# A change to a kernel

A Trainium2 kernel in Tile. Each change is traced through the code before it is run; then its result is given, and at the end why.

## The inputs

From the reference program:

~~~python
D_MODEL = 1024
BATCH = 1
SEQ = 256
DEPTH = 2
HEAD_DIM = 64
N_FOX = 6
N_DSA = 5
N_SB = 5
N_IDX_HEADS = 8
IDX_DIM = 64
TOPK_MAX = 256
N_MEM = 256
N_CA_HEADS = 4
CA_HEAD_DIM = 128
D_FF = 2816
ROPE_THETA = 10000.0
Q_BLOCK = 128
NORM_EPS = 1e-6
N_BRANCH = 3
HALF_STEP = 0.5
FGATE_BIAS_OFFSET = 3.0
FOX_W = N_FOX * HEAD_DIM
DSA_W = N_DSA * HEAD_DIM
SB_W = N_SB * HEAD_DIM
CA_W = N_CA_HEADS * CA_HEAD_DIM
IN_SPLITS = (3 * FOX_W, N_FOX, 3 * DSA_W, N_IDX_HEADS * IDX_DIM, IDX_DIM, N_IDX_HEADS, 3 * SB_W, N_BRANCH * D_MODEL)
D_IN = 3 * FOX_W + N_FOX + 3 * DSA_W + N_IDX_HEADS * IDX_DIM + IDX_DIM + N_IDX_HEADS + 3 * SB_W + N_BRANCH * D_MODEL
kernel_name = 'hybrid_fox_dsa_stickbreak_macaron_trunk'
_drawn_inputs = setup_inputs
def setup_inputs(seed: int = 0) -> dict:
    key = jax.random.key(seed)
    ks = jax.random.split(key, 24)
    f32 = jnp.float32
    def dense(k, shape):
        return jax.random.normal(k, shape, f32) * (shape[-2] ** -0.5)
    def gain(k, shape):
        return 1.0 + 0.02 * jax.random.normal(k, shape, f32)
    return {
        'x': jax.random.normal(ks[0], (BATCH, SEQ, D_MODEL), f32),
        'mem': jax.random.normal(ks[1], (BATCH, N_MEM, D_MODEL), f32),
        'positions': jnp.broadcast_to(jnp.arange(SEQ, dtype=jnp.int32), (BATCH, SEQ)),
        'ffn1_norm': gain(ks[2], (DEPTH, D_MODEL)),
        'ffn1_w_gu': dense(ks[3], (DEPTH, D_MODEL, 2 * D_FF)),
        'ffn1_w_down': dense(ks[4], (DEPTH, D_FF, D_MODEL)),
        'mix_norm': gain(ks[5], (DEPTH, D_MODEL)),
        'w_in': dense(ks[6], (DEPTH, D_MODEL, D_IN)),
        'b_fgate': FGATE_BIAS_OFFSET + 0.1 * jax.random.normal(ks[7], (DEPTH, N_FOX), f32),
        'w_fox_out': dense(ks[8], (DEPTH, FOX_W, D_MODEL)),
        'w_dsa_out': dense(ks[9], (DEPTH, DSA_W, D_MODEL)),
        'w_sb_out': dense(ks[10], (DEPTH, SB_W, D_MODEL)),
        'w_out': dense(ks[11], (DEPTH, D_MODEL, D_MODEL)),
        'ca_norm': gain(ks[12], (DEPTH, D_MODEL)),
        'mem_norm': gain(ks[13], (DEPTH, D_MODEL)),
        'ca_w_q': dense(ks[14], (DEPTH, D_MODEL, CA_W)),
        'ca_w_kv': dense(ks[15], (DEPTH, D_MODEL, 2 * CA_W)),
        'ca_w_o': dense(ks[16], (DEPTH, CA_W, D_MODEL)),
        'ffn2_norm': gain(ks[17], (DEPTH, D_MODEL)),
        'ffn2_w_gu': dense(ks[18], (DEPTH, D_MODEL, 2 * D_FF)),
        'ffn2_w_down': dense(ks[19], (DEPTH, D_FF, D_MODEL)),
        'final_norm': gain(ks[20], (D_MODEL,)),
    }
def setup_inputs(seed=0):
    import zlib
    import numpy as np
    out = dict(_drawn_inputs(seed))
    spreads = {}
    factors = {'ffn1_norm': 2.901,
     'b_fgate': 33.328,
     'ca_norm': 8.0,
     'mem_norm': 8.0,
     'ffn2_norm': 4.002,
     'final_norm': 8.746}
    for name, (base, spread) in spreads.items():
        noise = np.random.default_rng([zlib.crc32(name.encode()), seed]).standard_normal(out[name].shape)
        drawn = base * np.exp(spread * noise) if base else spread * noise
        out[name] = __import__('jax').numpy.asarray(drawn.astype(out[name].dtype))
    for name, factor in factors.items():
        out[name] = (out[name] * factor).astype(out[name].dtype)
    return out
~~~

## The kernel

This version passes the check below.

~~~python
from contextlib import ExitStack
import numpy as np
import concourse.bass as bass
import concourse.tile as tile
from concourse import mybir
from concourse._compat import with_exitstack
F32 = mybir.dt.float32
F32R = mybir.dt.float32r
I32 = mybir.dt.int32
AF = mybir.ActivationFunctionType
OP = mybir.AluOpType
AX = mybir.AxisListType
PSUM = bass.MemoryType.PSUM
L, D, S, FF, NM = 2, 1024, 256, 2816, 256
KD = D // 128
KF = FF // 128
NFOX, NDSA, NSB, NIDX, NCA = 6, 5, 5, 8, 4
FOX0, FOXF = 0, 1152
DSA0 = 1158
IQ0, IK0, IW0 = 2118, 2630, 2694
SB0 = 2702
G0 = 3662
NEG = -1.0e30
GONE = -3.0e38
EPS = 1e-6
@with_exitstack
def trunk(ctx: ExitStack, tc: tile.TileContext, x, mem, positions, ffn1_norm, ffn1_w_gu, ffn1_w_down,
          mix_norm, w_in, b_fgate, w_fox_out, w_dsa_out, w_sb_out, w_out, ca_norm, mem_norm, ca_w_q,
          ca_w_kv, ca_w_o, ffn2_norm, ffn2_w_gu, ffn2_w_down, final_norm, inv_freq, out):
    nc = tc.nc
    PE, ACT, DVE, POOL, SP = nc.tensor, nc.scalar, nc.vector, nc.gpsimd, nc.sync
    consts = ctx.enter_context(tc.tile_pool(name="consts", bufs=1))
    wts = ctx.enter_context(tc.tile_pool(name="wts", bufs=1))
    acts = ctx.enter_context(tc.tile_pool(name="acts", bufs=1))
    psum = ctx.enter_context(tc.tile_pool(name="psum", bufs=1, space=PSUM))
    def acc_ps():
        return psum.tile([128, 512], F32, name="acc", bufs=3)
    def qk_ps():
        return psum.tile([128, 512], F32, name="qk", bufs=2)
    def tr_ps():
        return psum.tile([128, 512], F32, name="tr", bufs=2)
    def o_ps():
        return psum.tile([128, 256], F32, name="ops", bufs=1)
    tabs = {"load": None, "ops": []}
    def table(name):
        with ExitStack() as es:
            for i in tabs["ops"]:
                es.enter_context(tc.issue_after(i.ins))
            tabs["load"] = ACT.preload_act_table_set(name)
        tabs["ops"] = []
    def tact(*a, **k):
        with tc.issue_after(tabs["load"].ins):
            i = ACT.activation(*a, **k)
        tabs["ops"].append(i)
    LNEXP, SILU, SIGM = "natural_log_exp_and_others", "silu_and_others", "sigmoid_and_others"
    table(LNEXP)
    share = {"pool": 0, "n": 0, "high": "ACT"}
    def groups(nk, per):
        n = -(-nk // per)
        base, r = divmod(nk, n)
        return [base + (i < r) for i in range(n)]
    def sub_split(lo, raw, h):
        share["n"] += 1
        eng = POOL if share["pool"] and share["n"] % share["pool"] == 0 else DVE
        eng.tensor_tensor(lo, raw, h.bitcast(F32), op=OP.subtract)
    def load_w(cols, first=None):
        n = sum(c.shape[1] for c in cols)
        rows = cols[0].shape[0]
        res = []
        k0 = 0
        for g in first or groups(-(-rows // 128), 2048 // n):
            full = min(g, rows // 128 - k0)
            rest = min(128, rows - (k0 + full) * 128) if full < g else 0
            raw = wts.tile([128, 2048], F32, name="wraw", bufs=3)
            rv = raw[:, :g * n].rearrange("p (k n) -> p k n", n=n)
            c0 = 0
            for c in cols:
                cs = slice(c0, c0 + c.shape[1])
                if full:
                    SP.dma_start(rv[:, :full, cs],
                                 c[k0 * 128:(k0 + full) * 128].rearrange("(k p) n -> p k n", p=128))
                if rest:
                    SP.dma_start(rv[:rest, full, cs], c[(k0 + full) * 128:])
                c0 += c.shape[1]
            k1 = 0
            for gg in groups(g, 1024 // n):
                h = wts.tile([128, 1024], F32R, name="wh", bufs=5)
                lo = wts.tile([128, 1024], F32R, name="wl", bufs=5)
                for p, a, b in ((128, k1, min(k1 + gg, full)), (rest, max(k1, full), k1 + gg)):
                    if b > a and p:
                        r = raw[:p, a * n:b * n]
                        o = slice((a - k1) * n, (b - k1) * n)
                        if share["high"] == "DVE":
                            DVE.tensor_copy(h[:p, o], r)
                        else:
                            ACT.activation(h[:p, o], r, AF.Copy)
                        sub_split(lo[:p, o], r, h[:p, o])
                for j in range(gg):
                    p = 128 if k1 + j < full else rest
                    res.append((h[:p, j * n:(j + 1) * n], lo[:p, j * n:(j + 1) * n]))
                k1 += gg
            k0 += g
        return res
    def mm3(ps, a, b, first, last):
        PE.matmul(ps, a[0], b[0], start=first, stop=False)
        PE.matmul(ps, a[0], b[1], start=False, stop=False)
        PE.matmul(ps, a[1], b[0], start=False, stop=last)
    def cols(w, s):
        return [v[:, s * 128:(s + 1) * 128] for v in w]
    def split(h, lo, src):
        ACT.activation(h, src, AF.Copy)
        DVE.tensor_tensor(lo, src, h.bitcast(F32), op=OP.subtract)
    def masked(t, fill, pattern, base, cm, cmp=OP.is_ge):
        POOL.affine_select(t, t, pattern=pattern, compare_op=cmp, fill=fill, base=base, channel_multiplier=cm)
    ones = consts.tile([128, 128], F32, name="ones")
    ident = consts.tile([128, 128], F32, name="ident")
    triones = consts.tile([128, 256], F32, name="triones")
    negu = consts.tile([128, 128], F32R, name="negu")
    negones = consts.tile([128, 128], F32R, name="negones")
    cmask = consts.tile([128, 384], F32, name="cmask")
    smask = consts.tile([128, 384], F32, name="smask")
    sel = consts.tile([128, NFOX, 128], F32R, name="sel")
    cneg = consts.tile([128, 256], F32R, name="cneg")
    gcol = consts.tile([128, 80], F32, name="gcol")
    cosf = consts.tile([128, 2, 64], F32, name="cosf")
    sinf = consts.tile([128, 2, 64], F32, name="sinf")
    bfg = consts.tile([128, L, NFOX], F32, name="bfg")
    xT = [consts.tile([128, S], F32, name=f"xT{k}") for k in range(KD)]
    xh = [consts.tile([128, S], F32R, name=f"xh{k}") for k in range(KD)]
    xl = [consts.tile([128, S], F32R, name=f"xl{k}") for k in range(KD)]
    xg = list(zip(xh, xl))
    def bcast(src, dims):
        return bass.AP(tensor=src.tensor, offset=src.offset, ap=[[0, 128]] + dims)
    def newton(r, ps, m, a, b):
        DVE.tensor_scalar(m, ps, 1.0 / D, EPS, op0=OP.mult, op1=OP.add)
        tact(a, m, AF.Ln)
        tact(b, a, AF.Exp, scale=-0.5)
        DVE.tensor_tensor(a, b, b, op=OP.mult)
        DVE.scalar_tensor_tensor(a, a, -0.5, m, op0=OP.mult, op1=OP.mult)
        DVE.scalar_tensor_tensor(r, a, 1.5, b, op0=OP.add, op1=OP.mult)
    def stats(sq):
        ps = tr_ps()
        PE.matmul(ps[:, :256], ones, sq, start=True, stop=True)
        for t in range(2):
            PE.matmul(ps[:, 256 + t:257 + t], sq[:, t * 128:(t + 1) * 128], ones[:, 0:1], start=True, stop=True)
        m = acts.tile([128, 258], F32, name="rs_m", bufs=1)
        a = acts.tile([128, 258], F32, name="rs_a", bufs=1)
        b = acts.tile([128, 258], F32, name="rs_b", bufs=1)
        r = acts.tile([128, 258], F32, name="rs_r", bufs=2)
        newton(r, ps[:, :258], m, a, b)
        return r
    sqacc = [None]
    def prep(k, src, h, lo, gi):
        scaled(k, src, h, lo, gi)
        square(k, src)
    def scaled(k, src, h, lo, gi):
        g = gcol[:, gi * 8 + k:gi * 8 + k + 1]
        ACT.activation(h, src, AF.Copy, scale=g)
        DVE.scalar_tensor_tensor(lo, src, g, h.bitcast(F32), op0=OP.mult, op1=OP.subtract)
    def square(k, src):
        sq = acts.tile([128, S], F32, name="sq", bufs=2)
        ACT.activation(sq, src, AF.Square)
        if k == 0:
            sqacc[0] = sq
        else:
            n = acts.tile([128, S], F32, name="sqa", bufs=2)
            POOL.tensor_tensor(n, sqacc[0], sq, op=OP.add)
            sqacc[0] = n
    GI = {"ffn1": 0, "mix": 2, "ca": 4, "ffn2": 6, "mem": 8}
    def rb2(r):
        return r[:, None, :256].to_broadcast([128, 2, 256])
    def transposed(src, k, bank=tr_ps):
        ps = bank()
        for j in range(2):
            for t in range(2):
                PE.transpose(ps[:, j * 256 + t * 128:j * 256 + (t + 1) * 128],
                             src[t][:, (k + j) * 128:(k + j + 1) * 128], ident)
        return ps
    POOL.memset(ident, 1.0)
    masked(ident, 0.0, [[-1, 128]], 0, 1, OP.is_equal)
    with tc.tile_pool(name="start", bufs=1) as st:
        xin = [st.tile([128, D], F32, name=f"xin{t}") for t in range(2)]
        gr = [st.tile([16 * n, 128], F32, name=f"gr{n}") for n in (1, 4)]
        for t in range(2):
            SP.dma_start(xin[t], x[0, t * 128:(t + 1) * 128, :])
        norms = (ffn1_norm, mix_norm, ca_norm, ffn2_norm, mem_norm)
        for i, nrm in enumerate(norms):
            ACT.dma_start(gr[0] if i == 0 else gr[1][(i - 1) * 16:i * 16, :],
                          nrm.rearrange("l (k p) -> (l k) p", p=128))
        ps = o_ps()
        PE.transpose(ps[:, :16], gr[0], ident[:16, :16])
        DVE.tensor_copy(gcol[:, :16], ps[:, :16])
        pss = [transposed(xin, k, (tr_ps, qk_ps)[k // 4]) for k in range(0, KD, 2)]
        xps = [p[:, j * 256:(j + 1) * 256] for p in pss for j in range(2)]
        for k in range(KD):
            scaled(k, xps[k], xh[k], xl[k], GI["ffn1"])
        for k in range(KD):
            DVE.tensor_copy(xT[k], xps[k])
            square(k, xT[k])
        ps = o_ps()
        PE.transpose(ps[:, :64], gr[1], ident[:64, :64])
        DVE.tensor_copy(gcol[:, 16:], ps[:, :64])
    POOL.memset(ones, 1.0)
    def late_constants(st):
        POOL.memset(triones, 1.0)
        masked(triones[:, :128], 0.0, [[1, 128]], 0, -1)
        POOL.memset(cmask, 0.0)
        POOL.memset(smask, 0.0)
        for c in (0, 256):
            masked(cmask[:, c:c + 128], NEG, [[-1, 128]], 0, 1)
            masked(smask[:, c:c + 128], NEG, [[1, 128]], -1, -1)
        selr = st.tile([128, NFOX, 128], F32, name="selr")
        selb = st.tile([128, NFOX, 128], F32, name="selb")
        for t, b in ((selr, 0), (selb, -32)):
            POOL.memset(t, 1.0)
            masked(t, 0.0, [[-1, NFOX], [0, 128]], b, 1, OP.is_equal)
        DVE.tensor_tensor(sel, selr, selb, op=OP.add)
        z = st.tile([128, 256], F32, name="zero")
        POOL.memset(z, 0.0)
        DVE.tensor_copy(cneg, z)
        n1 = st.tile([128, 128], F32, name="n1")
        POOL.memset(n1, -1.0)
        DVE.tensor_copy(negones, n1)
        n2 = st.tile([128, 128], F32, name="n2")
        POOL.memset(n2, -1.0)
        masked(n2, 0.0, [[-1, 128]], 0, 1)
        DVE.tensor_copy(negu, n2)
        pos = st.tile([128, 2], I32, name="pos")
        with nc.allow_non_contiguous_dma(reason="256 positions as columns"):
            POOL.dma_start(pos, positions.rearrange("o (t p) -> p (o t)", p=128))
        ifq = st.tile([128, 32], F32, name="ifq")
        POOL.dma_start(ifq, bcast(inv_freq, [[1, 32]]))
        POOL.dma_start(bfg, bcast(b_fgate, [[NFOX, L], [1, NFOX]]))
        posf = st.tile([128, 2], F32, name="posf")
        DVE.tensor_copy(posf, pos)
        ang = st.tile([128, 2, 32], F32, name="ang")
        for t in range(2):
            DVE.tensor_scalar(ang[:, t], ifq, posf[:, t:t + 1], None, op0=OP.mult)
        MAGIC = 12582912.0
        kk = st.tile([128, 2, 32], F32, name="kk")
        kh = st.tile([128, 2, 32], F32, name="kh")
        TWO_PI = 2.0 * np.pi
        DVE.tensor_scalar(kk, ang, float(np.float32(1.0 / TWO_PI)), MAGIC, op0=OP.mult, op1=OP.add)
        DVE.tensor_scalar(kk, kk, -MAGIC, None, op0=OP.add)
        DVE.tensor_scalar(kh, kk, 1.0 / 4096.0, MAGIC, op0=OP.mult, op1=OP.add)
        DVE.tensor_scalar(kh, kh, -MAGIC, 4096.0, op0=OP.add, op1=OP.mult)
        DVE.tensor_tensor(kk, kk, kh, op=OP.subtract)
        def cut(v, bits):
            u = 2.0 ** (np.floor(np.log2(v)) - bits + 1)
            return np.floor(v / u) * u
        c1 = 6.28125
        c2 = cut(TWO_PI - c1, 11)
        c3 = cut(TWO_PI - c1 - c2, 11)
        c4 = TWO_PI - c1 - c2 - c3
        for c in (c1, c2, c3, c4):
            for q in (kh, kk):
                DVE.scalar_tensor_tensor(ang, q, -float(np.float32(c)), ang, op0=OP.mult, op1=OP.add)
        PI_LO = 3.1415925
        HALF_PI = float(np.float32(np.pi / 2))
        DVE.tensor_scalar(kk, ang, HALF_PI, -float(np.float32(TWO_PI)), op0=OP.is_gt, op1=OP.mult)
        DVE.scalar_tensor_tensor(kk, ang, HALF_PI, kk, op0=OP.add, op1=OP.add)
        for dst, a in ((sinf, ang), (cosf, kk)):
            DVE.tensor_scalar(a, a, PI_LO, -PI_LO, op0=OP.min, op1=OP.max)
            tact(dst[:, :, 32:], a, AF.Sin)
        DVE.tensor_copy(cosf[:, :, :32], cosf[:, :, 32:])
        DVE.tensor_scalar(sinf[:, :, :32], sinf[:, :, 32:], -1.0, None, op0=OP.mult)
    def ffn(l, w_gu, w_down, next_gain):
        share["pool"] = 0
        first = next_gain == GI["mix"]
        r = stats(sqacc[0])
        table(SILU)
        with tc.tile_pool(name="ffn", bufs=1) as fp:
            hT = []
            for p in range(KF // 2):
                share["pool"] = 2 if first and p < 2 else 0
                wg = load_w([w_gu[l][:, p * 256:(p + 1) * 256]], (2, 2, 4) if first and p == 0 else None)
                wu = load_w([w_gu[l][:, FF + p * 256:FF + (p + 1) * 256]])
                for s in range(2):
                    ps = acc_ps()
                    for i, w in enumerate((wg, wu)):
                        for k in range(KD):
                            mm3(ps[:, i * 256:(i + 1) * 256], cols(w[k], s), xg[k], k == 0, k == KD - 1)
                    gu = fp.tile([128, 2, S], F32, name="gu", bufs=2)
                    DVE.tensor_tensor(gu, ps.rearrange("p (i n) -> p i n", i=2), rb2(r), op=OP.mult)
                    sg = fp.tile([128, S], F32, name="sg", bufs=2)
                    tact(sg, gu[:, 0], AF.Silu)
                    hm = fp.tile([128, S], F32, name="hm", bufs=2)
                    POOL.tensor_tensor(hm, sg, gu[:, 1], op=OP.mult)
                    f = 2 * p + s
                    h = fp.tile([128, S], F32R, name=f"hh{f}")
                    lo = fp.tile([128, S], F32R, name=f"hl{f}")
                    split(h, lo, hm)
                    hT.append((h, lo))
            if next_gain is None:
                return last_down(l, w_down, hT, fp)
            if first:
                late_constants(fp)
            for p in range(KD // 2):
                pss = [acc_ps() for _ in range(2)]
                k0 = 0
                for g in groups(KF, 8):
                    w = load_w([w_down[l][k0 * 128:(k0 + g) * 128, p * 256:(p + 1) * 256]])
                    for k in range(g):
                        for s in range(2):
                            mm3(pss[s][:, :256], cols(w[k], s), hT[k0 + k], k0 + k == 0, k0 + k == KF - 1)
                    k0 += g
                for s in range(2):
                    d = 2 * p + s
                    DVE.scalar_tensor_tensor(xT[d], pss[s][:, :256], 0.5, xT[d], op0=OP.mult, op1=OP.add)
                    prep(d, xT[d], xh[d], xl[d], next_gain)
    def last_down(l, w_down, hT, fp):
        table(LNEXP)
        xt = fp.tile([128, 2, D], F32, name="xtok")
        yt = fp.tile([128, 2, D], F32, name="ytok")
        gfin = fp.tile([128, D], F32, name="gfin")
        POOL.dma_start(gfin, bcast(final_norm, [[1, D]]))
        for t in range(2):
            for k in range(0, KD, 4):
                ps = tr_ps()
                for j in range(4):
                    PE.transpose(ps[:, j * 128:(j + 1) * 128], xT[k + j][:, t * 128:(t + 1) * 128], ident)
                ACT.activation(xt[:, t, k * 128:(k + 4) * 128], ps, AF.Copy)
        blocks = ((0, 512), (512, 256), (768, 256))
        ssq = fp.tile([128, 2, 3], F32, name="ssq")
        for i, (c0, n) in enumerate(blocks):
            pss = [acc_ps()[:, :n] for _ in range(2)]
            k0 = 0
            for g in groups(KF, 2048 // n):
                w = load_w([w_down[l][k0 * 128:(k0 + g) * 128, c0:c0 + n]])
                for k in range(g):
                    for t in range(2):
                        mm3(pss[t], cols(hT[k0 + k], t), w[k], k0 + k == 0, k0 + k == KF - 1)
                k0 += g
            for t in range(2):
                xs = xt[:, t, c0:c0 + n]
                DVE.scalar_tensor_tensor(xs, pss[t], 0.5, xs, op0=OP.mult, op1=OP.add)
                junk = fp.tile([128, 512], F32, name="junk", bufs=1)
                ACT.activation(junk[:, :n], xs, AF.Square, accum_out=ssq[:, t, i:i + 1])
                DVE.tensor_tensor(yt[:, t, c0:c0 + n], xs, gfin[:, c0:c0 + n], op=OP.mult)
        tt = [fp.tile([128, 2], F32, name=f"tt{i}") for i in range(5)]
        DVE.tensor_reduce(tt[0], ssq, axis=AX.X, op=OP.add)
        newton(tt[1], tt[0], tt[2], tt[3], tt[4])
        for c in range(2):
            cs = slice(c * 512, (c + 1) * 512)
            DVE.tensor_scalar(yt[:, 0, cs], yt[:, 0, cs], tt[1][:, 0:1], None, op0=OP.mult)
            ACT.activation(yt[:, 1, cs], yt[:, 1, cs], AF.Copy, scale=tt[1][:, 1:2])
            for t in range(2):
                (SP, ACT)[t].dma_start(out[0, t * 128:(t + 1) * 128, cs], yt[:, t, cs])
    Q0, Q1 = (0, 128), (128, 384)
    def mixer_cross(l):
        share["pool"] = 3
        table(LNEXP)
        r = stats(sqacc[0])
        W = w_in[l]
        with tc.tile_pool(name="mix", bufs=1) as mp:
            def t1(dt=F32):
                return mp.tile([128, S], dt, name="t1", bufs=16)
            def t2(dt=F32):
                return mp.tile([128, 2, S], dt, name="t2", bufs=12)
            def w384():
                return mp.tile([128, 384], F32, name="w384", bufs=5)
            def osplit(ps, n):
                h = mp.tile([128, S], F32R, name="osp", bufs=18)
                lo = mp.tile([128, S], F32R, name="osp", bufs=18)
                split(h[:n], lo[:n], ps[:n])
                return (h[:n], lo[:n])
            def proj_tok(c0, n, bank=acc_ps):
                w = load_w([W[:, c0:c0 + n]])
                pss = [bank() for _ in range(2)]
                for k in range(KD):
                    for t in range(2):
                        mm3(pss[t][:, :n], cols(xg[k], t), w[k], k == 0, k == KD - 1)
                return [p[:, :n] for p in pss]
            def proj_feat(cls, bank=acc_ps):
                w = load_w([W[:, a:b] for a, b in cls])
                ps = bank()
                for s in range(sum(b - a for a, b in cls) // 128):
                    for k in range(KD):
                        mm3(ps[:, s * 256:(s + 1) * 256], cols(w[k], s), xg[k], k == 0, k == KD - 1)
                return ps
            rc = [r[:, 256 + t:257 + t] for t in range(2)]
            rc8 = mp.tile([128, 2], F32, name="rc8")
            DVE.tensor_scalar(rc8, r[:, 256:258], 0.125, None, op0=OP.mult)
            def rope(ps, t, nh, scal, dst):
                v = ps.rearrange("p (h d) -> p h d", d=64)
                b = mp.tile([128, 5, 64], F32, name="rb", bufs=2)
                half = [128, nh, 32]
                DVE.scalar_tensor_tensor(dst, v, scal, cosf[:, t, None, :].to_broadcast([128, nh, 64]),
                                         op0=OP.mult, op1=OP.mult)
                DVE.scalar_tensor_tensor(b[:, :nh, :32], v[:, :, 32:], scal,
                                         sinf[:, t, None, :32].to_broadcast(half), op0=OP.mult, op1=OP.mult)
                DVE.scalar_tensor_tensor(b[:, :nh, 32:], v[:, :, :32], scal,
                                         sinf[:, t, None, 32:].to_broadcast(half), op0=OP.mult, op1=OP.mult)
                POOL.tensor_tensor(dst, dst, b[:, :nh], op=OP.add)
            def to_feat(src, n):
                res = []
                for c0 in range(0, n, 256):
                    ps = tr_ps()
                    m = min(256, n - c0)
                    ws = [min(128, m - j * 128) for j in range(-(-m // 128))]
                    for j, w in enumerate(ws):
                        for t in range(2):
                            PE.transpose(ps[:w, j * 256 + t * 128:j * 256 + (t + 1) * 128],
                                         src[t][:, c0 + j * 128:c0 + j * 128 + w], ident)
                    for j, w in enumerate(ws):
                        o = t1()
                        ACT.activation(o[:w], ps[:w, j * 256:(j + 1) * 256], AF.Copy)
                        res.append(o)
                return res
            it = [mp.tile([128, 10, 64], F32, name="it", bufs=2) for _ in range(2)]
            w8 = mp.tile([128, 2, NIDX], F32, name="w8")
            pss = proj_tok(IQ0, 320)
            for t in range(2):
                rope(pss[t], t, 5, rc[t], it[t][:, 0:5])
            pss = proj_tok(IQ0 + 320, 264, qk_ps)
            for t in range(2):
                DVE.tensor_scalar(w8[:, t], pss[t][:, 256:264], rc[t], float(np.float32(8 ** -0.5)) * 0.125,
                                  op0=OP.mult, op1=OP.mult)
                rope(pss[t][:, :256], t, 4, rc[t], it[t][:, 5:9])
                POOL.tensor_copy(it[t][:, 9], it[t][:, 8])
            iT = to_feat([v.rearrange("p h d -> p (h d)") for v in it], 640)
            sc = [mp.tile([128, c1 - c0], F32, name=f"sc{t}") for t, (c0, c1) in enumerate((Q0, Q1))]
            for h in range(NIDX):
                b = 64 * (h % 2)
                q = iT[h // 2]
                ps = qk_ps()
                PE.matmul(ps[:, 0:128], q[b:b + 64, 0:128], iT[4][b:b + 64, 0:128], start=True, stop=True)
                PE.matmul(ps[:, 128:384], q[b:b + 64, 128:256], iT[4][b:b + 64, :], start=True, stop=True)
                rl = w384()
                ACT.activation(rl, ps[:, :384], AF.Relu)
                for t, (c0, c1) in enumerate((Q0, Q1)):
                    DVE.scalar_tensor_tensor(sc[t], rl[:, c0:c1], w8[:, t, h:h + 1],
                                             cmask[:, c0:c1] if h == 0 else sc[t], op0=OP.mult, op1=OP.add)
            dmask = mp.tile([128, 384], F32, name="dmask")
            for t, (c0, c1) in enumerate((Q0, Q1)):
                for i in range(8):
                    m8 = mp.tile([128, 8], F32, name="m8", bufs=2)
                    DVE.max(m8, sc[t])
                    DVE.match_replace(sc[t], m8, sc[t], GONE)
                DVE.tensor_scalar(dmask[:, c0:c1], sc[t], -2.0e38, NEG, op0=OP.is_gt, op1=OP.mult)
            POOL.tensor_tensor(dmask, dmask, cmask, op=OP.add)
            def softmax_pv(lg, v, h, ot, b):
                nm = mp.tile([128, 2], F32, name="nm", bufs=4)
                sm = mp.tile([128, 2], F32, name="sm", bufs=4)
                p = lg
                for t, (c0, c1) in enumerate((Q0, Q1)):
                    DVE.tensor_reduce(nm[:, t:t + 1], lg[:, c0:c1], axis=AX.X, op=OP.max, negate=True)
                    tact(p[:, c0:c1], lg[:, c0:c1], AF.Exp, bias=nm[:, t:t + 1], accum_out=sm[:, t:t + 1])
                rs = mp.tile([128, 2], F32, name="rsm", bufs=4)
                DVE.reciprocal(rs, sm)
                for t, (c0, c1) in enumerate((Q0, Q1)):
                    DVE.tensor_scalar(p[:, c0:c1], p[:, c0:c1], rs[:, t:t + 1], None, op0=OP.mult)
                ps = tr_ps()
                for j in range(3):
                    PE.transpose(ps[:, j * 128:(j + 1) * 128], p[:, j * 128:(j + 1) * 128], ident)
                pT = w384()
                ACT.activation(pT, ps[:, :384], AF.Copy)
                pv(ot, b, v, h, pT[:, 0:256], pT[:, 256:384])
            def pv(ot, b, v, h, p0, p1):
                o = ot[b:b + 64, :]
                PE.matmul(o, v[0][:, h * 64:(h + 1) * 64], p0, start=True, stop=False)
                PE.matmul(o[:, 128:256], v[1][:, h * 64:(h + 1) * 64], p1, start=False, stop=True)
            def tok_v(pss, n):
                res = []
                for t in range(2):
                    v = mp.tile([128, 384], F32, name="vtok", bufs=4)
                    ACT.activation(v[:, :n], pss[t][:, :n], AF.Copy, scale=rc[t])
                    res.append(v)
                return res
            fqk = []
            for c in range(3):
                ps = proj_feat([(FOX0 + c * 256, FOX0 + (c + 1) * 256)])
                for s in range(2):
                    o = t1()
                    DVE.scalar_tensor_tensor(o, ps[:, s * 256:(s + 1) * 256], 0.125 if 2 * c + s < 3 else 1.0,
                                             r[:, :256], op0=OP.mult, op1=OP.mult)
                    fqk.append(o)
            pss = proj_tok(768, 390)
            fv = tok_v(pss, 384)
            y = mp.tile([128, 2, NFOX], F32, name="fy")
            for t in range(2):
                DVE.scalar_tensor_tensor(y[:, t], pss[t][:, 384:390], rc[t], bfg[:, l], op0=OP.mult, op1=OP.add)
            ay = mp.tile([128, 2, NFOX], F32, name="fay")
            lf = mp.tile([128, 2, NFOX], F32, name="lf")
            nlf = mp.tile([128, 2, NFOX], F32, name="nlf")
            ACT.activation(ay, y, AF.Abs)
            tact(ay, ay, AF.Exp, scale=-1.0)
            tact(ay, ay, AF.Ln, bias=1.0)
            DVE.scalar_tensor_tensor(lf, y, 0.0, ay, op0=OP.min, op1=OP.subtract)
            DVE.tensor_scalar(nlf, lf, -1.0, None, op0=OP.mult)
            ps = tr_ps()
            PE.matmul(ps[:NFOX, :256], nlf[:, 0], triones, start=True, stop=False)
            PE.matmul(ps[:NFOX, 128:256], nlf[:, 1], triones[:, :128], start=False, stop=True)
            PE.matmul(ps[:, 256:256 + NFOX], triones[:, :128], lf[:, 0], start=True, stop=True)
            PE.matmul(ps[:, 264:264 + NFOX], ones, lf[:, 0], start=True, stop=False)
            PE.matmul(ps[:, 264:264 + NFOX], triones[:, :128], lf[:, 1], start=False, stop=True)
            cq = mp.tile([128, 2, 8], F32, name="cq")
            for t in range(2):
                DVE.tensor_copy(cq[:, t, :NFOX], ps[:, 256 + 8 * t:256 + 8 * t + NFOX])
            ACT.activation(cneg[:NFOX], ps[:NFOX, :256], AF.Copy)
            DVE.tensor_tensor(cneg[32:32 + NFOX], ps[:NFOX, :256], cneg[:NFOX].bitcast(F32), op=OP.subtract)
            ofox = []
            for h in range(NFOX):
                q, k, b = fqk[h // 2], fqk[3 + h // 2], 64 * (h % 2)
                ps = qk_ps()
                PE.matmul(ps[:, 0:256], sel[:, h], cneg, start=True, stop=False)
                PE.matmul(ps[:, 0:128], q[b:b + 64, 0:128], k[b:b + 64, 0:128], start=False, stop=True)
                PE.matmul(ps[:, 256:512], sel[:, h], cneg, start=True, stop=False)
                PE.matmul(ps[:, 256:512], q[b:b + 64, 128:256], k[b:b + 64, :], start=False, stop=True)
                lg = w384()
                DVE.scalar_tensor_tensor(lg[:, 0:128], ps[:, 0:128], cq[:, 0, h:h + 1], cmask[:, 0:128],
                                         op0=OP.add, op1=OP.add)
                DVE.scalar_tensor_tensor(lg[:, 128:384], ps[:, 256:512], cq[:, 1, h:h + 1], cmask[:, 128:384],
                                         op0=OP.add, op1=OP.add)
                if b == 0:
                    ot = o_ps()
                softmax_pv(lg, fv, h, ot, b)
                if b:
                    ofox.append(osplit(ot, 128))
            dT = []
            dqk = [mp.tile([128, 10, 64], F32, name="it", bufs=2) for _ in range(2)]
            for i in range(2):
                dt = [v[:, 5 * i:5 * i + 5] for v in dqk]
                pss = proj_tok(DSA0 + 320 * i, 320)
                for t in range(2):
                    rope(pss[t], t, 5, (rc8[:, t:t + 1], rc[t])[i], dt[t])
                dT.append(to_feat([v.rearrange("p h d -> p (h d)") for v in dt], 320))
            dv = tok_v(proj_tok(DSA0 + 640, 320), 320)
            odsa = []
            for h in range(NDSA):
                q, k, b = dT[0][h // 2], dT[1][h // 2], 64 * (h % 2)
                ps = qk_ps()
                PE.matmul(ps[:, 0:128], q[b:b + 64, 0:128], k[b:b + 64, 0:128], start=True, stop=True)
                PE.matmul(ps[:, 128:384], q[b:b + 64, 128:256], k[b:b + 64, :], start=True, stop=True)
                lg = w384()
                DVE.tensor_tensor(lg, ps[:, :384], dmask, op=OP.add)
                if b == 0:
                    ot = o_ps()
                softmax_pv(lg, dv, h, ot, b)
                if b or h == NDSA - 1:
                    odsa.append(osplit(ot, 64 + b))
            gates = []
            def gate_proj(c0, c1):
                for c in range(c0, c1):
                    ps = proj_feat([(G0 + c * 256, G0 + (c + 1) * 256)])
                    g = t2()
                    DVE.tensor_tensor(g, ps.rearrange("p (i n) -> p i n", i=2), rb2(r), op=OP.mult)
                    gates.append(g)
            gate_proj(0, 5)
            sq, sk = [], []
            for i, lst in enumerate((sq, sk)):
                ps = proj_feat([(SB0 + 320 * i, SB0 + 320 * i + 256)])
                for s in range(2):
                    o = t1()
                    DVE.scalar_tensor_tensor(o, ps[:, s * 256:(s + 1) * 256], (0.125, 1.0)[i], r[:, :256],
                                             op0=OP.mult, op1=OP.mult)
                    lst.append(o)
            ps = proj_feat([(SB0 + 256, SB0 + 320), (SB0 + 576, SB0 + 640)])
            for i, lst in enumerate((sq, sk)):
                o = t1()
                DVE.scalar_tensor_tensor(o[:64], ps[64 * i:64 * i + 64, :256], (0.125, 1.0)[i],
                                         r[64 * i:64 * i + 64, :256], op0=OP.mult, op1=OP.mult)
                lst.append(o)
            sv = tok_v(proj_tok(SB0 + 640, 320), 320)
            osb = []
            for j in range(3):
                nh = 2 if j < 2 else 1
                zm = mp.tile([128, 2, 384], F32, name="zm", bufs=1)
                az = mp.tile([128, 2, 384], F32, name="az", bufs=1)
                sph = mp.tile([128, 2, 384], F32R, name="sph", bufs=1)
                spl = mp.tile([128, 2, 384], F32R, name="spl", bufs=1)
                zm, az, sph, spl = zm[:, :nh], az[:, :nh], sph[:, :nh], spl[:, :nh]
                for i in range(nh):
                    b = 64 * i
                    ps = qk_ps()
                    q, k = sq[j], sk[j]
                    PE.matmul(ps[:, 0:256], k[b:b + 64, 0:128], q[b:b + 64, :], start=True, stop=True)
                    PE.matmul(ps[:, 256:384], k[b:b + 64, 128:256], q[b:b + 64, 128:256], start=True, stop=True)
                    DVE.tensor_tensor(zm[:, i], ps[:, :384], smask, op=OP.add)
                ACT.activation(az, zm, AF.Abs)
                tact(az, az, AF.Exp, scale=-1.0)
                tact(az, az, AF.Ln, bias=1.0)
                DVE.scalar_tensor_tensor(az, zm, 0.0, az, op0=OP.max, op1=OP.add)
                split(sph, spl, az)
                ps0, ps1 = qk_ps(), qk_ps()
                p0 = ps0[:, :nh * 256].rearrange("p (h n) -> p h n", h=nh)
                p1 = ps1[:, :nh * 256].rearrange("p (h n) -> p h n", h=nh)
                for v in (sph, spl):
                    PE.matmul(p0, negu, v[:, :, 0:256], start=v is sph, stop=False)
                for v in (sph, spl):
                    PE.matmul(p0[:, :, 128:256], negones, v[:, :, 256:384], start=False, stop=v is spl)
                for v in (sph, spl):
                    PE.matmul(p1[:, :, 0:128], negu, v[:, :, 256:384], start=v is sph, stop=v is spl)
                DVE.tensor_tensor(zm[:, :, 0:256], p0, zm[:, :, 0:256], op=OP.add)
                DVE.tensor_tensor(zm[:, :, 256:384], p1[:, :, 0:128], zm[:, :, 256:384], op=OP.add)
                tact(az, zm, AF.Exp)
                ot = o_ps()
                for i in range(nh):
                    pv(ot, 64 * i, sv, 2 * j + i, az[:, i, 0:256], az[:, i, 256:384])
                osb.append(osplit(ot, 64 * nh))
            gate_proj(5, 12)
            table(SIGM)
            for g in gates:
                tact(g, g, AF.Sigmoid)
            table(LNEXP)
            mgn = []
            for k in range(0, KD, 2):
                mi = mp.tile([128, 2, 256], F32, name="mi", bufs=2)
                SP.dma_start(mi, mem[0, :, k * 128:(k + 2) * 128].rearrange("(t p) n -> p t n", p=128))
                ps = transposed([mi[:, t] for t in range(2)], 0)
                for j in range(2):
                    mgn.append((t1(F32R), t1(F32R)))
                    prep(k + j, ps[:, j * 256:(j + 1) * 256], mgn[-1][0], mgn[-1][1], GI["mem"] + l)
            rm = stats(sqacc[0])
            merged = []
            share["high"] = "DVE"
            for br, (wo, ot) in enumerate(((w_fox_out, ofox), (w_dsa_out, odsa), (w_sb_out, osb))):
                for cc in range(2):
                    w = load_w([wo[l][:, cc * 512:(cc + 1) * 512]])
                    for c in (2 * cc, 2 * cc + 1):
                        ps = acc_ps()
                        for s in range(2):
                            for k in range(3):
                                mm3(ps[:, s * 256:(s + 1) * 256], cols(w[k], 2 * (c % 2) + s), ot[k], k == 0, k == 2)
                        g = gates[br * 4 + c]
                        DVE.tensor_tensor(g, ps.rearrange("p (i n) -> p i n", i=2), g, op=OP.mult)
                        if br:
                            POOL.tensor_tensor(g, gates[br * 4 + c - 4], g, op=OP.add)
            for c in range(4):
                merged.append(t2(F32R))
            for c in range(4):
                lo = t2(F32R)
                split(merged[c], lo, gates[8 + c])
                merged[c] = (merged[c], lo)
            mg = [tuple(v[:, j] for v in merged[c]) for c in range(4) for j in range(2)]
            share["high"] = "ACT"
            scale = 128 ** -0.5
            def ca_proj(Wc, c0, rhs, rr):
                res = []
                for c in range(2):
                    w = load_w([Wc[:, c0 + c * 256:c0 + (c + 1) * 256]])
                    ps = acc_ps()
                    for s in range(2):
                        for k in range(KD):
                            mm3(ps[:, s * 256:(s + 1) * 256], cols(w[k], s), rhs[k], k == 0, k == KD - 1)
                    o = t2()
                    DVE.tensor_tensor(o, ps.rearrange("p (i n) -> p i n", i=2), rb2(rr), op=OP.mult)
                    res += [o[:, 0], o[:, 1]]
                return res
            kT = ca_proj(ca_w_kv[l], 0, mgn, rm)
            for c in range(4):
                w = load_w([w_out[l][:, c * 256:(c + 1) * 256]])
                for s in range(2):
                    ps = acc_ps()
                    d = 2 * c + s
                    for k in range(KD):
                        mm3(ps[:, :256], cols(w[k], s), mg[k], k == 0, k == KD - 1)
                    DVE.tensor_tensor(xT[d], ps[:, :256], xT[d], op=OP.add)
                    prep(d, xT[d], xh[d], xl[d], GI["ca"] + l)
            qT = ca_proj(ca_w_q[l], 0, xg, stats(sqacc[0]))
            w = load_w([ca_w_kv[l][:, 512:1024]])
            pss = [acc_ps() for _ in range(2)]
            for k in range(KD):
                for t in range(2):
                    mm3(pss[t], cols(mgn[k], t), w[k], k == 0, k == KD - 1)
            vm = []
            for t in range(2):
                v = mp.tile([128, 2, 256], F32, name="mi", bufs=2)
                ACT.activation(v.rearrange("p a b -> p (a b)"), pss[t], AF.Copy, scale=rm[:, 256 + t:257 + t])
                vm.append(v.rearrange("p a b -> p (a b)"))
            oc = []
            with tc.high_priority(offset=400):
                for h in range(NCA):
                    ps = qk_ps()
                    for t in range(2):
                        PE.matmul(ps[:, t * 256:(t + 1) * 256], qT[h][:, t * 128:(t + 1) * 128], kT[h],
                                  start=True, stop=True)
                    nm = mp.tile([128, 2], F32, name="nm", bufs=4)
                    sm = mp.tile([128, 2], F32, name="sm", bufs=4)
                    p = t2()
                    DVE.tensor_reduce(nm, ps.rearrange("p (t n) -> p t n", t=2), axis=AX.X, op=OP.max)
                    DVE.tensor_scalar(nm, nm, -scale, None, op0=OP.mult)
                    for t in range(2):
                        tact(p[:, t], ps[:, t * 256:(t + 1) * 256], AF.Exp, bias=nm[:, t:t + 1],
                             scale=scale, accum_out=sm[:, t:t + 1])
                    DVE.reciprocal(sm, sm)
                    for t in range(2):
                        DVE.tensor_scalar(p[:, t], p[:, t], sm[:, t:t + 1], None, op0=OP.mult)
                    ps = tr_ps()
                    for kt in range(2):
                        for t in range(2):
                            PE.transpose(ps[:, kt * 256 + t * 128:kt * 256 + (t + 1) * 128],
                                         p[:, t, kt * 128:(kt + 1) * 128], ident)
                    pT = t2()
                    ACT.activation(pT, ps.rearrange("p (k n) -> p k n", k=2), AF.Copy)
                    ot = o_ps()
                    for kt in range(2):
                        PE.matmul(ot, vm[kt][:, h * 128:(h + 1) * 128], pT[:, kt], start=kt == 0, stop=kt == 1)
                    oc.append(osplit(ot, 128))
            for c in range(4):
                w = load_w([ca_w_o[l][:, c * 256:(c + 1) * 256]])
                for s in range(2):
                    ps = acc_ps()
                    d = 2 * c + s
                    for k in range(NCA):
                        mm3(ps[:, :256], cols(w[k], s), oc[k], k == 0, k == NCA - 1)
                    DVE.tensor_tensor(xT[d], ps[:, :256], xT[d], op=OP.add)
                    prep(d, xT[d], xh[d], xl[d], GI["ffn2"] + l)
    for l in range(L):
        ffn(l, ffn1_w_gu, ffn1_w_down, GI["mix"] + l)
        mixer_cross(l)
        ffn(l, ffn2_w_gu, ffn2_w_down, GI["ffn1"] + 1 if l + 1 < L else None)
_INS = ['x', 'mem', 'positions', 'ffn1_norm', 'ffn1_w_gu', 'ffn1_w_down', 'mix_norm', 'w_in', 'b_fgate',
        'w_fox_out', 'w_dsa_out', 'w_sb_out', 'w_out', 'ca_norm', 'mem_norm', 'ca_w_q', 'ca_w_kv', 'ca_w_o',
        'ffn2_norm', 'ffn2_w_gu', 'ffn2_w_down', 'final_norm']
_OUTS = [((1, 256, 1024), 'float32')]
def kernel(**inputs):
    import concourse.bacc as _bacc
    from concourse.bass_utils import run_bass_kernel_spmd as _run
    nc = _bacc.Bacc("TRN2", target_bir_lowering=False, num_devices=1)
    arrays, args = {}, []
    def put(name, a):
        arrays[f"in_{name}_dram"] = a
        args.append(nc.dram_tensor(f"in_{name}_dram", a.shape, mybir.dt.from_np(a.dtype), kind="ExternalInput").ap())
    for name in _INS:
        put(name, np.ascontiguousarray(inputs[name]))
    put("inv_freq", (10000.0 ** (-np.arange(32) / 32.0)).astype(np.float32))
    for i, (shape, dtype) in enumerate(_OUTS):
        args.append(nc.dram_tensor(f"out_{i}_dram", shape, mybir.dt.from_np(np.dtype(dtype)),
                                   kind="ExternalOutput").ap())
    with tile.TileContext(nc, schedule_with_timeline_sim=True) as tc:
        trunk(tc, *args)
    r = _run(nc, [arrays], core_ids=[0])
    return r.results[0]["out_0_dram"]
~~~

## The check

Each version is built for the chip and then run in the instruction-level simulator with its race detector on. The run must end, and the outputs must be finite and agree with the reference within bounds. A version can fail by a data race, a semaphore race, a deadlock, NaN or inf, wrong values, a read of memory that it has not written, or a refusal by the build. The simulator fills memory that was never written with NaN and refuses most reads of bytes that still belong to an earlier tile. Tile gives a tile its slot at its first write; tiles of one tag take their slots in the order in which the code first writes them, while other ready work may be reordered; a deadlock over slots is found when the kernel is built.

## Change 1, to the kernel above

~~~diff
--- before.py
+++ after.py
@@ -131,13 +131,14 @@
     xg = list(zip(xh, xl))
     def bcast(src, dims):
         return bass.AP(tensor=src.tensor, offset=src.offset, ap=[[0, 128]] + dims)
+    last = {}
     def newton(r, ps, m, a, b):
         DVE.tensor_scalar(m, ps, 1.0 / D, EPS, op0=OP.mult, op1=OP.add)
         tact(a, m, AF.Ln)
         tact(b, a, AF.Exp, scale=-0.5)
         DVE.tensor_tensor(a, b, b, op=OP.mult)
         DVE.scalar_tensor_tensor(a, a, -0.5, m, op0=OP.mult, op1=OP.mult)
-        DVE.scalar_tensor_tensor(r, a, 1.5, b, op0=OP.add, op1=OP.mult)
+        last["r"] = DVE.scalar_tensor_tensor(r, a, 1.5, b, op0=OP.add, op1=OP.mult)
     def stats(sq):
         ps = tr_ps()
         PE.matmul(ps[:, :256], ones, sq, start=True, stop=True)
@@ -157,15 +158,17 @@
         g = gcol[:, gi * 8 + k:gi * 8 + k + 1]
         ACT.activation(h, src, AF.Copy, scale=g)
         DVE.scalar_tensor_tensor(lo, src, g, h.bitcast(F32), op0=OP.mult, op1=OP.subtract)
-    def square(k, src):
-        sq = acts.tile([128, S], F32, name="sq", bufs=2)
+    def square(k, src, sq=None):
+        if sq is None:
+            sq = acts.tile([128, S], F32, name="sq", bufs=2)
         ACT.activation(sq, src, AF.Square)
         if k == 0:
             sqacc[0] = sq
         else:
             n = acts.tile([128, S], F32, name="sqa", bufs=2)
-            POOL.tensor_tensor(n, sqacc[0], sq, op=OP.add)
+            i = POOL.tensor_tensor(n, sqacc[0], sq, op=OP.add)
             sqacc[0] = n
+            return i
     GI = {"ffn1": 0, "mix": 2, "ca": 4, "ffn2": 6, "mem": 8}
     def rb2(r):
         return r[:, None, :256].to_broadcast([128, 2, 256])
@@ -176,6 +179,7 @@
                 PE.transpose(ps[:, j * 256 + t * 128:j * 256 + (t + 1) * 128],
                              src[t][:, (k + j) * 128:(k + j + 1) * 128], ident)
         return ps
+    POOL.memset(ones, 1.0)
     POOL.memset(ident, 1.0)
     masked(ident, 0.0, [[-1, 128]], 0, 1, OP.is_equal)
     with tc.tile_pool(name="start", bufs=1) as st:
@@ -195,12 +199,10 @@
         for k in range(KD):
             scaled(k, xps[k], xh[k], xl[k], GI["ffn1"])
         for k in range(KD):
-            DVE.tensor_copy(xT[k], xps[k])
-            square(k, xT[k])
+            last["sq"] = square(k, xps[k], xT[k])
         ps = o_ps()
         PE.transpose(ps[:, :64], gr[1], ident[:64, :64])
         DVE.tensor_copy(gcol[:, 16:], ps[:, :64])
-    POOL.memset(ones, 1.0)
     def late_constants(st):
         POOL.memset(triones, 1.0)
         masked(triones[:, :128], 0.0, [[1, 128]], 0, -1)
@@ -268,11 +270,16 @@
         share["pool"] = 0
         first = next_gain == GI["mix"]
         r = stats(sqacc[0])
+        r_last = last["r"]
         table(SILU)
         with tc.tile_pool(name="ffn", bufs=1) as fp:
             hT = []
             for p in range(KF // 2):
-                share["pool"] = 2 if first and p < 2 else 0
+                share["pool"] = 4 if first and p < 3 else 0
+                if first and p == 2:
+                    with tc.issue_after(r_last.ins):
+                        for k in range(KD):
+                            DVE.tensor_copy(xT[k], xps[k])
                 wg = load_w([w_gu[l][:, p * 256:(p + 1) * 256]], (2, 2, 4) if first and p == 0 else None)
                 wu = load_w([w_gu[l][:, FF + p * 256:FF + (p + 1) * 256]])
                 for s in range(2):
@@ -294,7 +301,8 @@
             if next_gain is None:
                 return last_down(l, w_down, hT, fp)
             if first:
-                late_constants(fp)
+                with tc.issue_after(last["sq"].ins), tc.issue_after(r_last.ins):
+                    late_constants(fp)
             for p in range(KD // 2):
                 pss = [acc_ps() for _ in range(2)]
                 k0 = 0
~~~

### Trace

1. Hunks in the diff's order.
 - `last = {}`, and `newton` stores its final DVE instruction as `last["r"]`. No buffer changes.
 - `square(k, src, sq=None)` can take a caller's scratch tile and returns the POOL add, or `None` for k = 0. Tags `sq` and `sqa` are touched.
 - `POOL.memset(ones, 1.0)` moves ahead of the `ident` memset.
 - In the start block, `DVE.tensor_copy(xT[k], xps[k])` goes, and `square(k, xps[k], xT[k])` writes the square into `xT[k]`. PSUM tags `tr` and `qk` and the eight `xT` tiles are touched.
 - In `ffn`, `r_last = last["r"]` is captured. `share["pool"]` becomes 4 for p = 0, 1, 2 of the first call. At p = 2 the eight copies `DVE.tensor_copy(xT[k], xps[k])` run under `tc.issue_after(r_last.ins)`.
 - `late_constants(fp)` is traced under two `issue_after` blocks.

2. Names. `last["r"]` is set inside `newton`, which `stats` calls before `r_last = last["r"]`. `last["sq"]` is assigned for k = 0 to 7. At k = 0 it is `None`, and at k = 7 it is the add of `sqacc[0]` and `xT[7]`. `late_constants` is reached after that, so `.ins` exists. `xps` is a local of `trunk`, visible to the nested `ffn`, and no later statement in `trunk` rebinds it. These names close.

3. Operands. `ACT.activation(sq, src, AF.Square)` now reads PSUM fp32 and writes SBUF `xT[k]`, which the Trainium skill's PSUM page allows for ScalarE. `POOL.tensor_tensor(n, sqacc[0], sq, op=OP.add)` reads `xT[0]` or an `sqa` tile, plus `xT[k]`. All are SBUF, so GpSimd meets no PSUM operand. The delayed copy is DVE from PSUM fp32 to SBUF fp32. All are legal.

4. Does anything read `xT` while it still holds squares? The POOL adds for k = 1 to 7 read `xT[0]` to `xT[7]` as squares, which is intended. The next reader as the residual is `DVE.scalar_tensor_tensor(xT[d], pss[s][:, :256], 0.5, xT[d], ...)` in the down projection. It is traced after the p = 2 copies. `xg` comes from `xh` and `xl`, written by `scaled` from `xps` directly. The copies' write after the POOL reads is a tracked dependency. Values would therefore be right if the copies execute.

5. Rotation of `sqa`, bufs 2. Trip k = 1 writes n1 from `xT[0]` and `xT[1]`. Trip k = 2 writes n2 from n1 and `xT[2]`. Trip k = 3 needs n1's slot, and n1 was last read at k = 2. Trip 7 gives n7, read by `stats`. Every release comes earlier in the chain, so this tag closes.

6. PSUM tags: which tiles hold `xps`? `pss` is built with `(tr_ps, qk_ps)[k // 4]` for k = 0, 2, 4, 6. The values of `k // 4` are 0, 0, 1, 1. So T0 and T1 take both `tr` slots, and Q0 and Q1 take both `qk` slots. `xps[0]`, `xps[1]` lie in T0; `xps[2]`, `xps[3]` in T1; `xps[4]` to `xps[7]` in Q0 and Q1. Before the change, the last accessors of T0 and T1 were the `scaled` operations and the `tensor_copy` in the start block. Now their last accessors are the squares and the copies at p = 2.

7. Question: does any tile of those tags have to be written before the p = 2 copies? For `qk`, the ffn loop uses `acc_ps` only, and the next `qk_ps()` is in `mixer_cross`, so Q0 and Q1 may live on. For `tr`, the first statement of `ffn` that matters is `r = stats(sqacc[0])`, and `stats` begins with `ps = tr_ps()`. That is T2, the third tile of a tag declared `bufs=2`. Its first write is `PE.matmul(ps[:, :256], ones, sq, start=True, stop=True)`.

8. T2 needs the slot of T0 or T1. A tile's release depends on all of its accessors, and these include the late copies: `xps[0]` and `xps[1]` for T0, `xps[2]` and `xps[3]` for T1. Neither tile can be released before its two copies.

9. Could the scheduler pull the copies forward, ahead of `stats`? Ready work may be reordered, and the copies' data (the transposes in `xps`, the POOL reads of `xT`) does not depend on `stats`. But they are traced under `with tc.issue_after(r_last.ins):`, which adds an edge from `r_last` to each instruction on `r_last`'s engine. `r_last` is a DVE instruction and the copies are DVE instructions, so the edge applies to all eight.

10. What does `r_last` need? It is `DVE.scalar_tensor_tensor(r, a, 1.5, b, ...)`, reading `a` and `b`. Those come through Ln and Exp from `m`, and `m` from `DVE.tensor_scalar(m, ps, 1.0 / D, EPS, ...)` with `ps` = T2. `ffn` captured `r_last` right after this same `stats` call, and `first` is true only there.

11. The chain closes on itself. T2's first matmul waits for a `tr` slot. T0 and T1 are freed only after copies 0 to 3. Copies 0 to 3 are ordered after `r_last`. `r_last` waits for the read of T2, hence for T2's matmul. No third slot exists, because `tr` has 2 banks. The eight banks are all assigned as well: `acc` 3, `qk` 2, `tr` 2, `ops` 1.

12. Remaining places. `ones` is now memset earlier, and its readers follow. `share["pool"] = 4` sends every fourth subtraction to POOL on SBUF tiles `wraw`, `wh` and `wl`, the same operands as before. The `issue_after` around `late_constants` orders its POOL work after the k = 7 add and its DVE work after `r_last`. Both belong to the start of the first `ffn`, and neither depends on `late_constants`. Its ACT `Sin` calls get no edge from those two blocks. No cycle comes from that hunk.

13. Weighing: the added copies, legal and right in value by themselves, keep both `tr` banks live across the one `stats` call that needs a `tr` bank, and the explicit edge removes the reordering that could have freed them. This is independent of the schedule and is met while slots are assigned. No data race or wrong value can precede it. The forecast is a slot deadlock found at the build, on T2's first write.

Verdict before the run: it deadlocks (chance of passing: 4 in 100).

### Result

The version deadlocked.

~~~text
DeadlockException: Deadlock detected!
Tile acc_430 (needed by I-431, InstMatmult from kernel.py::105) is waiting for a slot of tag 'acc' (without tag= or offset=, a tile's tag is its name) of pool 'psum' (bufs=3); all of that tag's slots are held by acc_233, acc_292, acc_371.
Tile tr_187 (needed by I-188, InstMatmult from kernel.py::144) is waiting for a slot of tag 'tr' (without tag= or offset=, a tile's tag is its name) of pool 'psum' (bufs=2); all of that tag's slots are held by tr_125, tr_130.
Tile wh_503 (needed by I-505, InstActivation from kernel.py::96) is waiting for a slot of tag 'wh' (without tag= or offset=, a tile's tag is its name) of pool 'wts' (bufs=5); all of that tag's slots are held by wh_353, wh_357, wh_363, wh_367, wh_499.
Tile wraw_645 (needed by I-646, InstDMACopy from kernel.py::80) is waiting for a slot of tag 'wraw' (without tag= or offset=, a tile's tag is its name) of pool 'wts' (bufs=3); all of that tag's slots are held by wraw_497, wraw_507, wraw_635.
If the tiles on a line above must be live at the same time, raise bufs= for their tag or give some of them another tag.
  line 739, in kernel: with tile.TileContext(nc, schedule_with_timeline_sim=True) as tc:
~~~

## Trying a fix

Steps 8 to 11 found this: `tr_187`, needed by I-188, is the tile of `stats`, and `tr_125` and `tr_130` are T0 and T1. The `acc`, `wh` and `wraw` lines follow from the missing `r`. The first `stats` needs a bank outside `tr`.

~~~diff
--- before.py
+++ after.py
@@ -140,6 +140,6 @@
         DVE.scalar_tensor_tensor(a, a, -0.5, m, op0=OP.mult, op1=OP.mult)
         last["r"] = DVE.scalar_tensor_tensor(r, a, 1.5, b, op0=OP.add, op1=OP.mult)
-    def stats(sq):
-        ps = tr_ps()
+    def stats(sq, bank=tr_ps):
+        ps = bank()
         PE.matmul(ps[:, :256], ones, sq, start=True, stop=True)
         for t in range(2):
@@ -270,5 +270,5 @@
         share["pool"] = 0
         first = next_gain == GI["mix"]
-        r = stats(sqacc[0])
+        r = stats(sqacc[0], acc_ps if first else tr_ps)
         r_last = last["r"]
         table(SILU)
~~~

The first `stats` takes the first of three `acc` slots and waits only for the square chain and `ones`. Its reader `newton` frees the slot, `r_last` completes, and the late copies free `tr` and `qk`. No `tr` or `qk` tile is written between. The bank count stays eight, and 258 columns fit in 512. Later `acc` tiles queue behind this one, but it needs nothing from them. A fault hidden behind the deadlock is the remaining risk. Chance of passing: 90 in 100.

The patched version passed the check.

The run confirms that the slot cycle is gone and that the late copies, the POOL share and the ordered `late_constants` pass together; no hunk was tested alone, and the patched version was not run on a chip. The patch cures the fault for the check. All of the change stays; one of three `acc` banks serves the first `stats` until `newton` has read it. The first `stats` could also have taken the `ops` tag, if its tile were wide enough for 258 columns.

## Why change 1 failed

A tile's slot is freed only after all its accessors; the rule comes from the way Tile generates releases, and the message shows only that both slots were still held. An ordering edge that holds an accessor back therefore holds back the release as well.

Before the change, the copies into `xT[k]` stood in the start block, ahead of `stats`, and needed nothing from it, so the `tr` banks could be released before its tile was written.

On a chip. The build stops while the instructions are being ordered, so no program exists and nothing reaches a chip.

The trace in hindsight. Steps 7 to 11 decided it and hold: the third `tr` tile, the two held until the copies, and the edge from `r_last` that closes the cycle.

Two remarks beside the cause need correcting. Step 13 speaks of "the one `stats` call that needs a `tr` bank"; in that version all calls of `stats` take one, and the first is the one during which both banks are held. Step 12 says "Both belong to the start of the first `ffn`"; the k = 7 add is traced in the start block, before `ffn` is called, and that places it even earlier, so no cycle follows.

The failing build reached no values. The patched version's pass covers the values of step 4 and the POOL share of step 12, together and not one by one.

To carry over. When an access to a tile is moved later, compare the number of slots of its tag with the tiles of that tag that are then live before the moved access, and check whether a dependency or an ordering edge makes the access wait on a tile that finds no free slot.
